# A change to a kernel

A Trainium2 kernel in Tile for eight cores. Each change is traced through the code before it is run; then its result is given, and at the end why.

## The reference

~~~python
import math
import jax, jax.numpy as jnp
from jax import lax
import numpy as np
D_MODEL = 1024
BATCH = 1
SEQ = 512
DEPTH = 1
CHUNK = 64
SSD_DIM = D_MODEL
SSD_HEAD_DIM = 64
SSD_HEADS = SSD_DIM // SSD_HEAD_DIM
SSD_NGROUPS = 2
SSD_STATE = 128
SSD_CONV = 4
POOL_DIM = D_MODEL
POOL_WINDOWS = (2, 4, 8, 16)
POOL_GROUPS = len(POOL_WINDOWS)
POOL_GROUP_DIM = POOL_DIM // POOL_GROUPS
MIX_DIM = SSD_DIM + POOL_DIM
CONV_DIM = SSD_DIM + 2 * SSD_NGROUPS * SSD_STATE
IN_DIM = SSD_DIM + CONV_DIM + SSD_HEADS + POOL_DIM
D_FF = 2816
NORM_EPS = 1e-6
kernel_name = "hybrid_ssd_pool_macaron_block"
def rms_norm(x, g):
    xf = x.astype(jnp.float32)
    y = xf * lax.rsqrt(jnp.mean(xf * xf, axis=-1, keepdims=True) + NORM_EPS)
    return (y * g.astype(jnp.float32)).astype(x.dtype)
def swiglu(h, w_gate, w_up, w_down):
    return (jax.nn.silu(h @ w_gate) * (h @ w_up)) @ w_down
def causal_depthwise_conv(u, w, b):
    c = u.shape[-1]
    y = lax.conv_general_dilated(
        u, w.astype(u.dtype)[:, None, :], window_strides=(1,),
        padding=[(SSD_CONV - 1, 0)], dimension_numbers=('NWC', 'WIO', 'NWC'),
        feature_group_count=c)
    return y + b.astype(u.dtype)
def ssd_chunked_scan(xh, dt, A, Bh, Ch):
    b, s, h, p = xh.shape
    n = Bh.shape[-1]
    c = s // CHUNK
    X = (xh * dt[..., None]).reshape(b, c, CHUNK, h, p)
    Bc = Bh.reshape(b, c, CHUNK, h, n)
    Cc = Ch.reshape(b, c, CHUNK, h, n)
    A_cs = jnp.cumsum((dt * A).reshape(b, c, CHUNK, h).transpose(0, 3, 1, 2), axis=-1)
    causal = jnp.tril(jnp.ones((CHUNK, CHUNK), dtype=bool))
    L = jnp.exp(jnp.where(causal, A_cs[..., :, None] - A_cs[..., None, :], -jnp.inf))
    y_diag = jnp.einsum('bclhn,bcshn,bhcls,bcshp->bclhp', Cc, Bc, L, X)
    decay_states = jnp.exp(A_cs[..., -1:] - A_cs)
    states = jnp.einsum('bclhn,bhcl,bclhp->bchpn', Bc, decay_states, X)
    chunk_decay = jnp.exp(A_cs[..., -1])
    def step(carry, inp):
        st, dec = inp
        return dec[..., None, None] * carry + st, carry
    _, prev = lax.scan(step, jnp.zeros((b, h, p, n), jnp.float32),
                       (states.transpose(1, 0, 2, 3, 4), chunk_decay.transpose(2, 0, 1)))
    prev = prev.transpose(1, 0, 2, 3, 4)
    y_off = jnp.einsum('bclhn,bchpn,bhcl->bclhp', Cc, prev, jnp.exp(A_cs))
    return (y_diag + y_off).reshape(b, s, h, p)
def ssd_group(z, xbc, dt_raw, conv_w, conv_b, dt_bias, a_log, d_skip, ssd_norm):
    b, s, _ = z.shape
    xbc = jax.nn.silu(causal_depthwise_conv(xbc, conv_w, conv_b)).astype(jnp.float32)
    gn = SSD_NGROUPS * SSD_STATE
    xs = xbc[..., :SSD_DIM].reshape(b, s, SSD_HEADS, SSD_HEAD_DIM)
    rep = SSD_HEADS // SSD_NGROUPS
    Bh = jnp.repeat(xbc[..., SSD_DIM:SSD_DIM + gn].reshape(b, s, SSD_NGROUPS, SSD_STATE), rep, axis=2)
    Ch = jnp.repeat(xbc[..., SSD_DIM + gn:].reshape(b, s, SSD_NGROUPS, SSD_STATE), rep, axis=2)
    dt = jax.nn.softplus(dt_raw.astype(jnp.float32) + dt_bias.astype(jnp.float32))
    A = -jnp.exp(a_log.astype(jnp.float32))
    y = ssd_chunked_scan(xs, dt, A, Bh, Ch) + d_skip.astype(jnp.float32)[:, None] * xs
    yg = (y.reshape(b, s, SSD_DIM) * jax.nn.silu(z.astype(jnp.float32))).reshape(b, s, SSD_NGROUPS, -1)
    yg = yg * lax.rsqrt(jnp.mean(yg * yg, axis=-1, keepdims=True) + NORM_EPS)
    return (yg.reshape(b, s, SSD_DIM) * ssd_norm.astype(jnp.float32)).astype(z.dtype)
def multiscale_pool_group(u, pool_w, pool_scale):
    b, s, _ = u.shape
    uf = u.astype(jnp.float32).reshape(b, s, POOL_GROUPS, POOL_GROUP_DIM)
    csp = jnp.pad(jnp.cumsum(uf, axis=1), ((0, 0), (1, 0), (0, 0), (0, 0)))
    t = jnp.arange(s)
    outs = []
    for gi, win in enumerate(POOL_WINDOWS):
        cg = csp[:, :, gi]
        lo = jnp.pad(cg[:, :s + 1 - win], ((0, 0), (win - 1, 0), (0, 0)))
        cnt = jnp.minimum(t + 1, win).astype(jnp.float32)[None, :, None]
        outs.append((cg[:, 1:] - lo) / cnt - uf[:, :, gi])
    pooled = jnp.stack(outs, axis=2)
    y = jnp.einsum('bsgc,gcd->bsgd', pooled, pool_w.astype(jnp.float32)).reshape(b, s, POOL_DIM)
    return (y * pool_scale.astype(jnp.float32)).astype(u.dtype)
def setup_float32(seed: int = 0) -> dict:
    key = jax.random.key(0)
    ks = jax.random.split(key, 24)
    f32 = jnp.float32
    def nrm(k, shape, scale):
        return jax.random.normal(k, shape, f32) * scale
    def gain(k, shape):
        return 1.0 + 0.05 * jax.random.normal(k, shape, f32)
    L = DEPTH
    dt0 = jnp.exp(jax.random.uniform(ks[9], (L, SSD_HEADS), f32) * (math.log(0.1) - math.log(1e-3)) + math.log(1e-3))
    dt_bias = dt0 + jnp.log(-jnp.expm1(-dt0))
    return {
        "x": jax.random.normal(ks[0], (BATCH, SEQ, D_MODEL), f32),
        "ffn1_norm": gain(ks[1], (L, D_MODEL)),
        "ffn1_w_gate": nrm(ks[2], (L, D_MODEL, D_FF), D_MODEL ** -0.5),
        "ffn1_w_up": nrm(ks[3], (L, D_MODEL, D_FF), D_MODEL ** -0.5),
        "ffn1_w_down": nrm(ks[4], (L, D_FF, D_MODEL), D_FF ** -0.5),
        "mix_norm": gain(ks[5], (L, D_MODEL)),
        "w_in": nrm(ks[6], (L, D_MODEL, IN_DIM), D_MODEL ** -0.5),
        "conv_w": nrm(ks[7], (L, SSD_CONV, CONV_DIM), SSD_CONV ** -0.5),
        "conv_b": nrm(ks[8], (L, CONV_DIM), 0.02),
        "dt_bias": dt_bias,
        "a_log": jnp.log(jax.random.uniform(ks[10], (L, SSD_HEADS), f32, 1.0, 16.0)),
        "d_skip": gain(ks[11], (L, SSD_HEADS)),
        "ssd_norm": gain(ks[12], (L, SSD_DIM)),
        "pool_w": nrm(ks[13], (L, POOL_GROUPS, POOL_GROUP_DIM, POOL_GROUP_DIM), POOL_GROUP_DIM ** -0.5),
        "pool_scale": gain(ks[14], (L, POOL_DIM)),
        "w_out": nrm(ks[15], (L, MIX_DIM, D_MODEL), MIX_DIM ** -0.5),
        "ffn2_norm": gain(ks[16], (L, D_MODEL)),
        "ffn2_w_gate": nrm(ks[17], (L, D_MODEL, D_FF), D_MODEL ** -0.5),
        "ffn2_w_up": nrm(ks[18], (L, D_MODEL, D_FF), D_MODEL ** -0.5),
        "ffn2_w_down": nrm(ks[19], (L, D_FF, D_MODEL), D_FF ** -0.5),
        "final_norm": gain(ks[20], (D_MODEL,)),
    }
def reference_float32(x, ffn1_norm, ffn1_w_gate, ffn1_w_up, ffn1_w_down, mix_norm, w_in, conv_w, conv_b,
              dt_bias, a_log, d_skip, ssd_norm, pool_w, pool_scale, w_out, ffn2_norm,
              ffn2_w_gate, ffn2_w_up, ffn2_w_down, final_norm):
    for i in range(DEPTH):
        x = x + 0.5 * swiglu(rms_norm(x, ffn1_norm[i]), ffn1_w_gate[i], ffn1_w_up[i], ffn1_w_down[i])
        h = rms_norm(x, mix_norm[i])
        proj = h @ w_in[i]
        o1 = SSD_DIM
        o2 = o1 + CONV_DIM
        o3 = o2 + SSD_HEADS
        z, xbc, dt_raw, u = proj[..., :o1], proj[..., o1:o2], proj[..., o2:o3], proj[..., o3:]
        y_ssd = ssd_group(z, xbc, dt_raw, conv_w[i], conv_b[i], dt_bias[i], a_log[i], d_skip[i], ssd_norm[i])
        y_pool = multiscale_pool_group(u, pool_w[i], pool_scale[i])
        x = x + jnp.concatenate([y_ssd, y_pool], axis=-1) @ w_out[i]
        x = x + 0.5 * swiglu(rms_norm(x, ffn2_norm[i]), ffn2_w_gate[i], ffn2_w_up[i], ffn2_w_down[i])
    return rms_norm(x, final_norm)
_drawn_inputs = setup_float32
def setup_float32(seed=0):
    import zlib
    import numpy as np
    out = dict(_drawn_inputs(seed))
    spreads = {}
    factors = {'conv_b': 4.047, 'ffn2_norm': 3.817}
    for name, (base, spread) in spreads.items():
        noise = np.random.default_rng([zlib.crc32(name.encode()), seed]).standard_normal(out[name].shape)
        drawn = base * np.exp(spread * noise) if base else spread * noise
        out[name] = __import__('jax').numpy.asarray(drawn.astype(out[name].dtype))
    for name, factor in factors.items():
        out[name] = (out[name] * factor).astype(out[name].dtype)
    return out
def setup_inputs():
    return {k: jnp.asarray(v).astype(jnp.bfloat16) for k, v in setup_float32(0).items()}
def reference(**inputs):
    out = reference_float32(**{k: v.astype(jnp.float32) for k, v in inputs.items()})
    return jax.tree.map(lambda v: v.astype(jnp.bfloat16), out)
~~~

## The kernel

This version passes the check below. Parts that the changes do not touch are left out, as marked.

~~~python
import numpy as np
import ml_dtypes
import concourse.bass as bass
from concourse.masks import make_identity
from concourse import mybir
AF = mybir.ActivationFunctionType
ALU = mybir.AluOpType
AX = mybir.AxisListType
BF = mybir.dt.bfloat16
F32 = mybir.dt.float32
GROUPS = [list(range(8))]
NH = 2
S = 512
D = 1024
TH = S // NH
T = TH // 8
Q = 128 // T
DW = D // Q
KQ = DW // 128
NT = TH // 128
NB = TH // 64
FF = 352
FT = [(0, 128), (128, 128), (256, 96)]
EPS = 1e-6
# ... lines 25 to 41 left out
    pair = (p[:, None] % T) == (p[None, :] % T)
# ... lines 43 to 56 left out
def kernel(tc, ins, outs):
# ... lines 58 to 70 left out
    ):
        def W(shape, dt, name, tag=None):
            return wp.tile(shape, dt, name=name, tag=tag or name)
        def K(shape, dt, tag, bufs=2):
            return kp.tile(shape, dt, name=tag, tag=tag, bufs=bufs)
        def PM():
            return pm.tile([128, 512], F32, name="mm", tag="mm")
        def PS():
            return psm.tile([128, 512], F32, name="sm", tag="sm")
        def PX():
            return pxp.tile([128, 512], F32, name="px", tag="px")
        def PY():
            return pyp_.tile([128, 512], F32, name="py", tag="py")
        DATA = mybir.DependencyInfo(mybir.DependencyClass.Sync, mybir.DependencyReason.DATA)
# ... lines 85 to 87 left out
        dma = nc.sync.dma_start
        chain = []
        gate = [None]
        def cdma(depth=3, **kw):
            d = nc.sync.dma_start(**kw)
            if gate[0] is not None:
                tc.add_manual_dep(d.ins, gate[0].name, DATA, reason="pace loads")
            if len(chain) >= depth:
                tc.add_manual_dep(d.ins, chain[-depth].name, DATA, reason="pace loads")
            chain.append(d.ins)
            return d
        def kview(ap):
            return ap.rearrange("(k p) c -> p k c", p=128)
        xt = [W([128, D], BF, f"xt{i}") for i in range(4)]
        wg1 = W([128, 8, FF], BF, "wg1")
# ... lines 103 to 105 left out
        wgv = kview(ins["ffn1_w_gate"][0])
# ... lines 107 to 111 left out
        epsc = W([128, 1], F32, "epsc")
# ... lines 113 to 115 left out
        first_ = W([128, 1], F32, "first")
        nc.scalar.activation(first_[:], epsc[:], AF.Tanh)
        ones_bf = W([128, 128], BF, "ones_bf")
        nc.vector.memset(ones_bf[:], 1.0)
        def xload(i):
            h, il = divmod(i, NT)
            rows = x[h * TH:(h + 1) * TH, :].rearrange("(s i a) c -> i s a c", s=8, i=NT)
            dma(out=xt[i][:], in_=rows[il])
        prow_ = [0]
        def prows(ap, n, eng=nc.sync):
            eng.dma_start(out=prm[prow_[0]:prow_[0] + n, :], in_=ap)
            prow_[0] += n
        xload(0)
        xload(1)
        for k in (0, 4):
            dma(out=wg1[:, k:k + 4], in_=wgv[:, k:k + 4])
        for k in (0, 4):
            dma(out=wu1[:, k:k + 4], in_=wuv[:, k:k + 4])
        xload(2)
        xload(3)
        wd1 = W([128, 3, D], BF, "wd1")
        dma(out=wd1[:, 0:2, :], in_=ins["ffn1_w_down"][0][0:256, :].rearrange("(j p) d -> p j d", p=128))
        dma(out=wd1[0:96, 2, :], in_=ins["ffn1_w_down"][0][256:352, :])
        dma(out=rest[:], in_=c_rest[:, :])
        wiv = kview(ins["w_in"][0])
        offs = {"B": 2048 + grp * 128, "C": 2304 + grp * 128, "x": 1024 + pid * 128,
                "z": pid * 128, "u": 2576 + pid * 128}
        win = {nm: W([128, 8, 130 if nm == "u" else 128], BF, f"win{nm}") for nm in offs}
        def load_win(nm):
            cdma(out=win[nm][:, :, 0:128], in_=wiv[:, :, bass.ds(offs[nm], 128)])
        load_win("u")
        for nm, eng in (("mix_norm", nc.scalar), ("ffn2_norm", nc.scalar), ("ssd_norm", nc.sync),
                        ("pool_scale", nc.sync)):
# ... lines 149 to 167 left out
        wg2 = W([128, 8, FF], BF, "wg2", "wg1")
        wu2 = W([128, 8, FF], BF, "wu2", "wu1")
        wd2 = W([128, 3, D], BF, "wd2", "wd1")
        gf = W([128, DW], BF, "gf")
        def load_wo(*cs):
            for c in cs:
                for k in range(c * 2, c * 2 + 2):
                    cdma(out=wo[:, k, :], in_=wov[:, k, :])
        def loads1(after):
            gate[0] = after
            load_win("z")
# ... lines 179 to 181 left out
            load_wo(4, 5)
        def loads2(after):
            gate[0] = after
            load_wo(6, 7, 0, 1, 2, 3)
        def loads3(after):
            gate[0] = after
            wgv2 = kview(ins["ffn2_w_gate"][0])
# ... lines 189 to 199 left out
        onesf = W([128, 128], F32, "onesf")
# ... lines 201 to 208 left out
        pair = W([128, 128], F32, "pair")
# ... lines 210 to 218 left out
        for n, pn in enumerate(("dt_bias", "a_log")):
            nc.gpsimd.dma_start(out=hv[:, n, :], in_=ins[pn][0:1, :].to_broadcast([128, 2]))
        for hh in range(2):
            nc.gpsimd.dma_start(out=dsk[hh * 64:(hh + 1) * 64, :],
                                in_=ins["d_skip"][0:1, hh:hh + 1].to_broadcast([64, 1]))
        cv = W([128, 55], F32, "cv")
        def load_cols(src, n, c0):
            pt = PS()[:, 0:n]
            nc.tensor.matmul(pt, lhsT=src[:], rhs=ident[0:n, 0:n], start=True, stop=True)
            nc.vector.tensor_copy(cv[:, c0:c0 + n], pt)
        g1, gm, g3, gs, gp = (cv[:, 8 * n:8 * n + 8] for n in range(5))
        cwc = lambda n, k: cv[:, 40 + n * 4 + k:41 + n * 4 + k]
        cbc = lambda n: cv[:, 52 + n:53 + n]
        I32 = mybir.dt.int32
        epsr = W([128, 2 * T], F32, "epsr")
        nc.gpsimd.memset(epsr[:], 2048 * EPS / 128)
        mhalf = W([128, 2], F32, "mhalf")
        nc.gpsimd.memset(mhalf[:], -0.5)
        def rsqrt(x_, n=1, scale=1.0, eps=0.0):
            xs = K([128, n], F32, f"rq_x{n}", 3)
            y = K([128, n], F32, f"rq_y{n}", 4)
            (nc.gpsimd if eps else nc.vector).tensor_scalar(xs[:], x_, scale, eps, ALU.mult, ALU.add)
            nc.gpsimd.tensor_tensor(y[:], xs[:], mhalf[:, 0:n], ALU.pow)
            return y
        xT = [W([128, 8, TH], BF, f"xT{h}") for h in range(NH)]
        rcol = [W([128, NT], F32, f"rcol{h}") for h in range(NH)]
        rrow = [W([128, TH], F32, f"rrow{h}") for h in range(NH)]
        def s0t(i):
            h, il = divmod(i, NT)
            for hf in range(2):
                pt = (PM() if h == 0 else PS() if il else PY() if hf else PX()).rearrange("p (k t) -> p k t", k=4)
                for k in range(4):
                    kt = hf * 4 + k
                    nc.tensor.matmul(pt[:, k, :], lhsT=xt[i][:, kt * 128:(kt + 1) * 128], rhs=ident[:],
                                     start=True, stop=True)
                if hf == 0:
                    nc.vector.tensor_tensor(
                        xT[h][:, 0:4, il * 128:(il + 1) * 128], pt,
                        g1[:, 0:4].unsqueeze(2).to_broadcast([128, 4, 128]), ALU.mult)
                else:
                    for k in range(4):
                        nc.scalar.activation(xT[h][:, 4 + k, il * 128:(il + 1) * 128], pt[:, k, :], AF.Copy,
                                             scale=g1[:, 4 + k:5 + k])
        def s0s(i, on_act, after=None):
            ss = K([128, 1], F32, "ss", 4)
            junk = K([128, D], BF, f"junk{int(on_act)}", 1)
            if on_act:
                nc.scalar.activation(junk[:], xt[i][:], AF.Square, accum_out=ss[:])
            else:
                d = nc.vector.tensor_tensor_reduce(out=junk[:], in0=xt[i][:], in1=xt[i][:], op0=ALU.mult, op1=ALU.add,
                                                   scale=1.0, scalar=0.0, accum_out=ss[:])
                if after is not None:
                    tc.add_manual_dep(d.ins, after.name, DATA, reason="order")
            return ss
        def s0n(h, sss):
            dg = K([128, TH], BF, "dg")
            for il in range(NT):
                y = rsqrt(sss[il][:], 1, 1.0, D * EPS)
                self_last[0] = nc.vector.tensor_scalar(dg[:, il * 128:(il + 1) * 128], ident32[:], y[:], None, ALU.mult).ins
                nc.gpsimd.tensor_scalar(rcol[h][:, il:il + 1], y[:], 32.0, None, ALU.mult)
            return dg
        def s0r(h, dg):
            pt = PS()[:, 0:TH]
            nc.tensor.matmul(pt, lhsT=ones_bf[:], rhs=dg[:], start=True, stop=True)
            nc.scalar.copy(rrow[h][:], pt)
        dest = {}
        ham = W([128, 17, 8 * T], BF, "ham")
        nc.gpsimd.memset(ham[:, 0], 0.0)
        hamv = ham.rearrange("p r (k t) -> p r k t", k=8)
        core = nc.tensor.partition_id()
# ... lines 289 to 301 left out
        class Exchange:
            def __init__(self):
                self.sem = cc.sems[turn[0] % len(cc.sems)]
                turn[0] += 1
                self.inc, self.dsts = 0, []
# ... lines 307 to 309 left out
            def done(self):
                cc.wait_inc(self.sem, self.inc, acquire=self.dsts)
        def exchange(kind, dst, src, pat):
            ex = Exchange()
            ex.send(kind, dst, src, pat)
            ex.done()
            return dst
        def warm(n):
            pt = PS()
            for _ in range(n):
                nc.tensor.matmul(pt[:, 0:128], lhsT=ones_bf[:], rhs=ones_bf[:], start=True, stop=True,
                                 skip_group_check=True)
        class FFN:
            def __init__(self, h, f, rhs_of, wg, wu, wd, raw=False):
                self.h, self.f, self.rhs, self.w, self.wd, self.raw = h, f, rhs_of, (wg, wu), wd, raw
                self.banks, self.sg, self.hid = {}, {}, {}
            def mm(self, j, gu):
                if j != 1:
                    self.banks[j // 2, gu] = PM()
                f0, fs = FT[j]
                o = (j % 2) * TH
                for k in range(8):
                    mm_ = nc.tensor.matmul(self.banks[j // 2, gu][0:fs, o:o + TH], lhsT=self.w[gu][:, k, f0:f0 + fs],
                                           rhs=self.rhs(k), start=(k == 0), stop=(k == 7), skip_group_check=True)
                self_last[0] = mm_.ins
            def view(self, b, gu):
                n, fs = (2, 128) if b == 0 else (1, 96)
                return n, fs, self.banks[b, gu][0:fs, 0:n * TH]
            def evg(self, b):
                n, fs, v = self.view(b, 0)
                if self.raw:
                    gr = K([128, n * TH], F32, f"gr{n}", 1)
                    nc.vector.tensor_tensor(
                        gr[0:fs].rearrange("f (n t) -> f n t", n=n), v.rearrange("f (n t) -> f n t", n=n),
                        rrow[self.h][0:fs].unsqueeze(1).to_broadcast([fs, n, TH]), ALU.mult)
                    v = gr[0:fs]
                th = K([128, n * TH], BF, f"th{n}")
                nc.scalar.activation(th[0:fs], v, AF.Tanh, scale=0.5)
                self.sg[b] = (th, v)
            def evs(self, b):
                n, fs, _ = self.view(b, 0)
                th, v = self.sg[b]
                self.sg[b] = K([128, n * TH], BF, f"sg{n}")
                nc.vector.scalar_tensor_tensor(self.sg[b][0:fs], th[0:fs], 1.0, v, ALU.add, ALU.mult)
            def evu(self, b):
                n, fs, v = self.view(b, 1)
                hj = K([128, n * TH], BF, f"hid{n}")
                nc.vector.tensor_tensor(hj[0:fs], self.sg[b][0:fs], v, ALU.mult)
                for m in range(n):
                    self.hid[b * 2 + m] = hj[:, m * TH:(m + 1) * TH]
            def down(self, i, between=None):
                pb = K([128, D], BF, "pb", 3)
                pd = [PM(), PM()]
                for js in ((0, 1), (2,)):
                    if between and js == (2,):
                        between()
                    for n in range(2):
                        for j in js:
                            fs = FT[j][1]
                            nc.tensor.matmul(pd[n][:], lhsT=self.hid[j][0:fs, i * 128:(i + 1) * 128],
                                             rhs=self.wd[0:fs, j, n * 512:(n + 1) * 512], start=(j == 0),
                                             stop=(j == 2), skip_group_check=True)
                if self.raw:
                    rc = rcol[self.h][:, i:i + 1]
                    nc.scalar.activation(pb[:, 0:512], pd[0][:], AF.Copy, scale=rc)
                    nc.vector.tensor_scalar(pb[:, 512:1024], pd[1][:], rc, None, ALU.mult)
                else:
                    nc.scalar.copy(pb[:, 0:512], pd[0][:])
                    nc.vector.tensor_copy(pb[:, 512:1024], pd[1][:])
                if i == 0:
                    self.ex = Exchange()
                self.ex.send("rearrange", dest[f"rb{self.f}{self.h}{i}"], pb, "R (S a) f -> S (R a) f")
                if i == NT - 1:
                    self.ex.done()
# ... lines 384 to 399 left out
        def red(f, h, residual, tiles=range(NT), px=None):
            if px is None:
                px = PX()[:, 0:DW]
                nc.tensor.matmul(px, lhsT=ident[:], rhs=residual, start=True, stop=False, skip_group_check=True)
            for i in tiles:
                for q in range(Q):
                    mm = nc.tensor.matmul(px[q * T:(q + 1) * T, :], lhsT=sel[:, i, :],
                                          rhs=dest[f"rb{f}{h}{i}"][:, q * DW:(q + 1) * DW],
                                          start=False, stop=(i == NT - 1), skip_group_check=True)
            self_last[0] = mm.ins
            return px
        self_last = [None]
        def sumsq(px):
            junk = K([128, DW], BF, "junk2", 1)
            ss = K([128, 1], F32, "ss2")
            nc.scalar.activation(junk[:], px, AF.Square, accum_out=ss[:])
            return ss
        def row_rstd(ss, scale=1.0):
            pt = PS()[:, 0:1]
            nc.tensor.matmul(pt, lhsT=onesf[:], rhs=epsc[:], start=True, stop=False)
            nc.tensor.matmul(pt, lhsT=pair[:], rhs=ss[:], start=False, stop=True)
            return rsqrt(pt, 1, scale)
        def split(h, px):
            xb = K([128, DW], BF, "xb")
            nc.vector.tensor_copy(xb[:], px)
            return xb
        def nr1(ss):
            r = row_rstd(ss)
            def rest_():
                dg = K([128, 128], BF, "dg2")
                nc.vector.tensor_scalar(dg[:], ident32[:], r[:], None, ALU.mult)
                return dg
            return rest_
        def nr2(xb, dg, g, name):
            dg = dg()
            pt = PS()[:, 0:KQ * 128].rearrange("p (k q t) -> p k q t", k=KQ, q=Q)
            for k in range(KQ):
                nc.tensor.matmul(pt[:, k, :, :], lhsT=xb[:, k * 128:(k + 1) * 128], rhs=dg[:], start=True, stop=True)
            hs = K([128, 8 * T], BF, "hs")
            hsv = hs.rearrange("p (q k t) -> p k q t", q=Q, k=KQ)
            gv = g.rearrange("p (q k) -> p k q", q=Q)
            for k in range(KQ):
                nc.vector.tensor_tensor(hsv[:, k], pt[:, k], gv[:, k].unsqueeze(2).to_broadcast([128, Q, T]), ALU.mult)
            ha = exchange("repeat", dest[f"ha{name}"], hs, "R p f -> S p R f")
            return ha.rearrange("p r (k t) -> p r k t", k=8)
# ... lines 445 to 462 left out
        def diags():
            for k in range(4):
                nc.scalar.activation(cdiag[:, 0, k, :], ident[:], AF.Copy, scale=cwh[:, k:k + 1])
            nc.scalar.activation(Ddiag[:], ident[:], AF.Copy, scale=dskf[:])
        usb = [W([128, 128], BF, f"usb{i}") for i in range(4)]
        sz = [W([128, TH], BF, f"sz{h}") for h in range(NH)]
# ... lines 469 to 474 left out
        class Mixer:
            def __init__(self, h, ha):
                self.h, self.ha, self.t0, self.g0 = h, ha, h * TH, h * NT
                self.Gs, self.Ms = {}, {}
# ... lines 479 to 531 left out
            def dt2(self):
                prow = PM().rearrange("p (h t) -> p h t", h=2)
                for hh in range(2):
                    for j in range(NT):
                        for s in range(2):
                            nc.tensor.matmul(prow[:, hh, j * 128:TH],
                                             lhsT=dhl[:, s, self.g0 + j, hh:hh + 1].to_broadcast([128, 128]),
                                             rhs=tri1[:, 0:TH - j * 128], start=(j == 0 and s == 0),
                                             stop=(j == NT - 1 and s == 1), skip_group_check=True)
                self.row = K([128, 2, TH], F32, "row")
                nc.scalar.copy(self.row[:], prow)
                self.cm = K([128, 2, NT, 128], F32, "cm")
                for i in range(NT):
                    nc.gpsimd.tensor_tensor(self.cm[:, :, i, :], self.row[:, :, i * 128:(i + 1) * 128],
                                            maskp.unsqueeze(1).to_broadcast([128, 2, 128]), ALU.add)
# ... lines 547 to 555 left out
            def bc2(self):
                pc = PM()[:, 0:128].rearrange("p (n t) -> p n t", n=2)
                for n in range(2):
                    for k in range(4):
                        nc.tensor.matmul(pc[:, n, :], lhsT=cdiag[:, 1 + n, k, :], rhs=self.pbc[:, n, 29 + k:93 + k],
                                         start=(k == 0), stop=(k == 3), skip_group_check=True)
                self.pc = pc
            def bc3(self):
                pc = self.pc
                th = K([128, 2, 64], BF, "thb")
                bcs = K([128, 2, 64], BF, "bcs")
                for n in range(2):
                    nc.scalar.activation(th[:, n, :], pc[:, n, :], AF.Tanh, bias=cbh[:, 1 + n:2 + n])
                nc.vector.tensor_scalar(th[:], th[:], 1.0, None, ALU.add)
                for n in range(2):
                    nc.vector.scalar_tensor_tensor(bcs[:, n, :], pc[:, n, :], cbh[:, 1 + n:2 + n],
                                                   th[:, n, :], ALU.add, ALU.mult)
                exchange("repeat", dest[f"bc{self.h}"], bcs, "R p n f -> S p n R f")
            def proj(self, nm):
                p_ = PM()[:, 0:TH]
                pv = p_.rearrange("p (r t) -> p r t", r=8)
                for k in range(8):
                    nc.tensor.matmul(pv, lhsT=win[nm][:, k, :], rhs=self.ha[:, :, k, :], start=(k == 0),
                                     stop=(k == 7))
                if nm == "z":
                    tz = K([128, TH], BF, "tz")
                    nc.scalar.activation(tz[:], p_, AF.Tanh, scale=0.5)
                    self.z = lambda: nc.vector.scalar_tensor_tensor(sz[self.h][:], tz[:], 1.0, p_, ALU.add, ALU.mult)
                else:
                    nc.vector.tensor_copy(pre["x"][:, 3 + self.t0:3 + self.t0 + TH], p_)
            def conv(self):
                t0 = self.t0
                pc = PM()[:, 0:TH]
                for k in range(4):
                    nc.tensor.matmul(pc, lhsT=cdiag[:, 0, k, :], rhs=pre["x"][:, t0 + k:t0 + k + TH],
                                     start=(k == 0), stop=(k == 3))
                th = K([128, TH], BF, "thc")
                nc.scalar.activation(th[:], pc, AF.Tanh, bias=cbh[:, 0:1])
                self.cx = pc, th
            def conv2(self):
                t0 = self.t0
                pc, th = self.cx
                nc.vector.tensor_scalar(th[:], th[:], 1.0, None, ALU.add)
                nc.vector.scalar_tensor_tensor(act["x"][:, t0:t0 + TH], pc, cbh[:, 0:1], th[:], ALU.add, ALU.mult)
            def xt(self):
                t0, g0 = self.t0, self.g0
                ptx = PM()[:, 0:NT * 128].rearrange("p (i c) -> p i c", i=NT)
                for i in range(NT):
                    nc.tensor.matmul(ptx[:, i, :], lhsT=act["x"][:, t0 + i * 128:t0 + (i + 1) * 128], rhs=ident[:],
                                     start=True, stop=True, skip_group_check=True)
                nc.vector.tensor_tensor(
                    Xd[:, g0:g0 + NT, :].rearrange("p i (h c) -> p i h c", h=2),
                    ptx.rearrange("p i (h c) -> p i h c", h=2),
                    dts[:, g0:g0 + NT, :].unsqueeze(3).to_broadcast([128, NT, 2, 64]), ALU.mult)
                self.py = PY()[:, 0:TH]
                nc.tensor.matmul(self.py, lhsT=Ddiag[:], rhs=act["x"][:, t0:t0 + TH], start=True, stop=False,
                                 skip_group_check=True)
            def G(self, j):
                t0, g0 = self.t0, self.g0
                c0 = max(0, j - g0) * 128
                w = TH - c0
                pg_ = PM()[:, 0:w]
                h, jl = divmod(j, NT)
                nc.tensor.matmul(pg_.rearrange("p (r t) -> p r t", t=64),
                                 lhsT=dest[f"bc{h}"][:, 0, bass.ds(group4 + jl * 2, 2), :].rearrange("p r t -> p (r t)"),
                                 rhs=dest[f"bc{self.h}"][:, 1, bass.ds(group4 + c0 // 64, w // 64), :],
                                 start=True, stop=True)
                E = K([128, 2, TH], BF, "E", 3)
                M = K([128, 2, TH], BF, "M", 3)
                for hh in range(2):
                    b_ = (ncx if j < g0 else ncs)[:, j, hh:hh + 1]
                    if j < g0:
                        nc.scalar.activation(E[:, hh, 0:w], self.row[:, hh, :], AF.Exp, bias=b_)
                    elif w > 128:
                        nc.scalar.activation(E[:, hh, 128:w], self.row[:, hh, c0 + 128:TH], AF.Exp, bias=b_)
                if j >= g0:
                    for hh in range(2):
                        nc.scalar.activation(E[:, hh, 0:128], self.cm[:, hh, j - g0, :], AF.Exp, bias=ncs[:, j, hh:hh + 1])
                self.Gs[j] = (E, pg_)
                self.Ms[j] = (M, c0, w)
            def M(self, j):
                (E, pg_), (M, c0, w) = self.Gs[j], self.Ms[j]
                nc.vector.tensor_tensor(M[:, :, 0:w], E[:, :, 0:w], pg_.unsqueeze(1).to_broadcast([128, 2, w]),
                                        ALU.mult)
            def Y(self, j):
                M, c0, w = self.Ms[j]
                for hh in range(2):
                    nc.tensor.matmul(self.py[hh * 64:(hh + 1) * 64, c0:TH], lhsT=Xd[:, j, hh * 64:(hh + 1) * 64],
                                     rhs=M[:, hh, 0:w], start=False, stop=(j == self.g0 + NT - 1),
                                     skip_group_check=True)
            def gate(self):
                yg = K([128, 8, T], BF, "yg")
                nc.vector.tensor_tensor(yg[:].rearrange("p r t -> p (r t)"), self.py, sz[self.h][:], ALU.mult)
                exchange("rearrange", dest[f"yr{self.h}"], yg, "R p S f -> S p R f")
            def rp1(self):
                pr = dest[f"pr{self.h}"]
                pyp = PS()[:, 0:8 * T].rearrange("p (k t) -> p k t", k=8)
                for g in range(4):
                    for dd in range(2):
                        for c in range(2):
                            nc.tensor.matmul(pyp[:, g * 2 + dd, :],
                                             lhsT=wpool[:, g * 2 + c, dd * 128:(dd + 1) * 128],
                                             rhs=pr[:, g * 2 + c, :], start=(c == 0), stop=(c == 1),
                                             skip_group_check=True)
                self.ypT = K([128, 8, T], BF, "ypT")
                self.yp = lambda: nc.vector.tensor_tensor(self.ypT[:], pyp, gp.unsqueeze(2).to_broadcast([128, 8, T]), ALU.mult)
            def wout(self, src, k0, last):
                for k in range(8):
                    for q in range(Q):
                        nc.tensor.matmul(self.px[q * T:(q + 1) * T, :], lhsT=src[:, k, :],
                                         rhs=wo[:, k0 + k, q * DW:(q + 1) * DW], start=False,
                                         stop=(last and k == 7), skip_group_check=True)
            def rp2(self):
                self.px = PX()[:, 0:DW]
                for k in range(8):
                    for q in range(Q):
                        nc.tensor.matmul(self.px[q * T:(q + 1) * T, :], lhsT=self.ypT[:, k, :],
                                         rhs=wo[:, 8 + k, q * DW:(q + 1) * DW], start=(k == 0), stop=(k == 7),
                                         skip_group_check=True)
# ... lines 675 to 677 left out
            def rs(self):
                yr = dest[f"yr{self.h}"]
                sq = K([128, 8, T], BF, "sq")
                ygg = K([128, 8, T], BF, "ygg")
                self.sqi = nc.vector.tensor_tensor(sq[:], yr[:], yr[:], ALU.mult).ins
                nc.gpsimd.tensor_tensor(ygg[:], yr[:], gsh[:].unsqueeze(2).to_broadcast([128, 8, T]), ALU.mult)
                self.sq, self.ygg = sq, ygg
            def rs2(self):
                sq, ygg = self.sq, self.ygg
                self.S = PM().rearrange("p (g c) -> p g c", g=2)
                ps_ = PS()[:, 0:2]
                def part(g):
                    for k in range(g * 4, g * 4 + 4):
                        for q in range(Q):
                            nc.tensor.matmul(self.S[q * T:(q + 1) * T, g, :], lhsT=ygg[:, k, :],
                                             rhs=wo[:, k, q * DW:(q + 1) * DW], start=(k % 4 == 0),
                                             stop=(k % 4 == 3), skip_group_check=True)
                nc.tensor.matmul(ps_, lhsT=onesf[:], rhs=epsr[:, 0:2], start=True, stop=False, skip_group_check=True)
                for k in range(8):
                    for q in range(Q):
                        nc.tensor.matmul(ps_[q * T:(q + 1) * T, k // 4:k // 4 + 1], lhsT=sq[:, k, :],
                                         rhs=ones_bf[:, 0:1], start=False, stop=(k % 4 == 3), skip_group_check=True)
                part(0)
                part(1)
                self.r = rsqrt(ps_, 2)
            def join(self):
                xs = K([128, DW], F32, "xs", 1)
                nc.vector.scalar_tensor_tensor(xs[:], self.S[:, 0], self.r[:, 0:1], self.xp[:], ALU.mult, ALU.add)
                xb = K([128, DW], BF, "xb")
                nc.vector.scalar_tensor_tensor(xb[:], self.S[:, 1], self.r[:, 1:2], xs[:], ALU.mult, ALU.add)
                return xb
        def finish1(ss):
            r32 = row_rstd(ss, 1.0 / 1024)
            return r32
        def finish2(h, px, r32):
            ob = K([128, DW], BF, "ob")
            nc.vector.scalar_tensor_tensor(ob[:], px, r32[:], gf[:], ALU.mult, ALU.mult)
            oa = exchange("repeat", dest[f"oa{h}"], ob, "R p f -> S p R f")
            ov = out[0].rearrange("(h r t) (q f) -> h q t r f", h=NH, r=8, q=Q)
            for q in range(Q):
                eng = nc.scalar if h == 1 and q % 2 else nc.sync
                eng.dma_start(out=ov[h, q], in_=oa[q * T:(q + 1) * T])
        ET = mybir.EngineType
        with (
            tc.collective(replica_groups=GROUPS, shared_outs=[t[:] for t in dest.values()], sems=8) as cc,
            tc.manual_schedule(engines={ET.PE, ET.Activation, ET.Pool, ET.DVE}),
        ):
            warm(22)
            load_cols(prm0, 8, 0)
            s0t(0)
            warm(4)
            s0t(1)
            dg = s0n(0, [s0s(0, True), s0s(1, False)])
            A = FFN(0, "a", lambda k: xT[0][:, k, :], wg1, wu1, wd1, True)
            B = FFN(1, "a", lambda k: xT[1][:, k, :], wg1, wu1, wd1, True)
            A.mm(0, 0)
            A.mm(1, 0)
            A.mm(2, 0)
            A.mm(0, 1)
            ss2 = s0s(2, True)
            s0r(0, dg)
            s0t(2)
            A.evg(0)
            A.mm(1, 1)
            A.evg(1)
            s0t(3)
            A.evs(0)
            A.mm(2, 1)
            A.evu(0)
            A.evs(1)
# ... lines 748 to 752 left out
            A.down(1)
            B.mm(1, 0)
            loads1(self_last[0])
            s0r(1, dg)
            params()
            B.evg(0)
            B.mm(0, 1)
            B.evs(0)
            B.mm(1, 1)
            B.evu(0)
            pxA = red("a", 0, xres[0][:])
            ssA = sumsq(pxA)
            xbA = split(0, pxA)
            B.mm(2, 0)
            dgA = nr1(ssA)
            B.evg(1)
            B.mm(2, 1)
            loads2(self_last[0])
            B.evs(1)
            haA = nr2(xbA, dgA, gm, "m0")
            B.evu(1)
            diags()
            B.down(0)
            B.down(1)
            MA = Mixer(0, haA)
            MA.bc1()
            MA.u()
            loads3(self_last[0])
            MA.soft()
            MA.proj("x")
            pxB = red("a", 1, xres[1][:])
            ssB = sumsq(pxB)
            MA.pool()
            MA.bc2()
            MA.dt1()
            dgB = nr1(ssB)
            MA.bc3()
            xbB = split(1, pxB)
            MA.dt2()
            MA.conv()
            haB = nr2(xbB, dgB, gm, "m1")
            MA.conv2()
            MA.proj("z")
            MA.rp1()
            MA.G(0)
            MA.G(1)
            MA.yp()
            MA.xt()
            MA.M(0)
            MA.z()
            MA.M(1)
            MA.rp2()
            MA.Y(0)
            MA.Y(1)
            MA.gate()
            MA.rp3(xbA)
            MB = Mixer(1, haB)
            MB.bc1()
            MB.u()
            MA.rs()
            MB.soft()
            MB.proj("x")
            MA.rs2()
            MB.pool()
            MB.bc2()
            MB.bc3()
            MB.dt1()
            MB.dt2()
            xbA = MA.join()
            ssA = sumsq(xbA[:])
            MB.conv()
            MB.rp1()
            dgA = nr1(ssA)
            MB.conv2()
            MB.yp()
            MB.G(0)
            MB.G(1)
            MB.proj("z")
            haA = nr2(xbA, dgA, g3, "f0")
            A = FFN(0, "b", lambda k: haA[:, :, k, :].rearrange("p s (i a) -> p i s a", i=NT), wg2, wu2, wd2)
            MB.xt()
            MB.M(0)
            MB.M(1)
            MB.z()
            MB.rp2()
            MB.G(2)
            MB.G(3)
            MB.M(2)
            MB.M(3)
            MB.Y(0)
            MB.Y(1)
            MB.Y(2)
            MB.Y(3)
            MB.gate()
            MB.rp3(xbB)
            A.mm(0, 0)
            A.mm(1, 0)
            MB.rs()
            A.evg(0)
            A.evs(0)
            A.mm(0, 1)
            MB.rs2()
            A.mm(1, 1)
            xbB = MB.join()
            ssB = sumsq(xbB[:])
# ... lines 858 to 867 left out
            B = FFN(1, "b", lambda k: haB[:, :, k, :].rearrange("p s (i a) -> p i s a", i=NT), wg2, wu2, wd2)
            B.mm(0, 0)
            B.mm(1, 0)
            B.evg(0)
            B.evs(0)
            B.mm(0, 1)
            pxA = red("b", 0, xbA[:])
            ssA = sumsq(pxA)
            B.mm(1, 1)
            B.evu(0)
            r32 = finish1(ssA)
            B.mm(2, 0)
            B.evg(1)
            B.evs(1)
            B.mm(2, 1)
            B.evu(1)
            finish2(0, pxA, r32)
            B.down(0)
            B.down_last(1)
            root = K([128, 1], F32, "root")
            nc.scalar.activation(root[:], epsc[:], AF.Sqrt)
            warm(8)
            pxB = red("b", 1, xbB[:])
            ssB = sumsq(pxB)
            pt = PS()[:, 0:1]
            nc.tensor.matmul(pt, lhsT=onesf[:], rhs=epsc[:], start=True, stop=False)
            nc.tensor.matmul(pt, lhsT=pair[:], rhs=ssB[:], start=False, stop=True)
            root = K([128, 1], F32, "root")
            nc.scalar.activation(root[:], pt, AF.Sqrt, scale=1.0 / D)
            r32 = K([128, 1], F32, "r32")
            nc.vector.reciprocal(r32[:], root[:])
            finish2(1, pxB, r32)
~~~

## The check

Each version is built for the chip and then run in the instruction-level simulator with its race detector on. The run must end, and the outputs must be finite and agree with the reference within bounds. A version can fail by a data race, a semaphore race, a deadlock, NaN or inf, wrong values, a read of memory that it has not written, or a refusal by the build. The simulator fills memory that was never written with NaN and refuses most reads of bytes that still belong to an earlier tile. Tile gives a tile its slot at its first write; tiles of one tag take their slots in the order in which the code first writes them, while other ready work may be reordered; a deadlock over slots is found when the kernel is built. The race detector takes semaphore waits and drains, with what follows from them, as order. Queue order serves between TensorE's matmuls and transposes, except in the row-tile case below; on another engine it does not order a compute instruction's write after an earlier compute instruction's read, whatever the distance. It also counts as data races, when nothing orders them, two engines on one PSUM bank and 32-partition quadrant, reads included; two matmuls from different row tiles of one tiling mode into one bank and quadrant; and two Pool instructions in which different Q7 cores both read or both write the same 16 partitions, the cores being counted from each operand's start partition. A wait on an engine's compute instruction covers its earlier compute instructions. Most reads of SBUF or PSUM bytes last written under another tensor's name are refused, padding included.

## Change 1, to the kernel above

~~~diff
--- before.py
+++ after.py
@@ -127,8 +127,8 @@
             prow_[0] += n
         xload(0)
         xload(1)
-        for k in (0, 4):
-            dma(out=wg1[:, k:k + 4], in_=wgv[:, k:k + 4])
+        for k in range(0, 8, 2):
+            dma(out=wg1[:, k:k + 2], in_=wgv[:, k:k + 2])
         for k in (0, 4):
             dma(out=wu1[:, k:k + 4], in_=wuv[:, k:k + 4])
         xload(2)
@@ -230,14 +230,12 @@
         cwc = lambda n, k: cv[:, 40 + n * 4 + k:41 + n * 4 + k]
         cbc = lambda n: cv[:, 52 + n:53 + n]
         I32 = mybir.dt.int32
-        epsr = W([128, 2 * T], F32, "epsr")
-        nc.gpsimd.memset(epsr[:], 2048 * EPS / 128)
         mhalf = W([128, 2], F32, "mhalf")
         nc.gpsimd.memset(mhalf[:], -0.5)
-        def rsqrt(x_, n=1, scale=1.0, eps=0.0):
+        def rsqrt(x_, n=1, scale=1.0, eps=0.0, sbuf=False):
             xs = K([128, n], F32, f"rq_x{n}", 3)
             y = K([128, n], F32, f"rq_y{n}", 4)
-            (nc.gpsimd if eps else nc.vector).tensor_scalar(xs[:], x_, scale, eps, ALU.mult, ALU.add)
+            (nc.gpsimd if sbuf else nc.vector).tensor_scalar(xs[:], x_, scale, eps, ALU.mult, ALU.add)
             nc.gpsimd.tensor_tensor(y[:], xs[:], mhalf[:, 0:n], ALU.pow)
             return y
         xT = [W([128, 8, TH], BF, f"xT{h}") for h in range(NH)]
@@ -273,7 +271,7 @@
         def s0n(h, sss):
             dg = K([128, TH], BF, "dg")
             for il in range(NT):
-                y = rsqrt(sss[il][:], 1, 1.0, D * EPS)
+                y = rsqrt(sss[il][:], 1, 1.0, D * EPS, True)
                 self_last[0] = nc.vector.tensor_scalar(dg[:, il * 128:(il + 1) * 128], ident32[:], y[:], None, ALU.mult).ins
                 nc.gpsimd.tensor_scalar(rcol[h][:, il:il + 1], y[:], 32.0, None, ALU.mult)
             return dg
@@ -323,12 +321,12 @@
             def __init__(self, h, f, rhs_of, wg, wu, wd, raw=False):
                 self.h, self.f, self.rhs, self.w, self.wd, self.raw = h, f, rhs_of, (wg, wu), wd, raw
                 self.banks, self.sg, self.hid = {}, {}, {}
-            def mm(self, j, gu):
-                if j != 1:
+            def mm(self, j, gu, k0=0, k1=8):
+                if j != 1 and k0 == 0:
                     self.banks[j // 2, gu] = PM()
                 f0, fs = FT[j]
                 o = (j % 2) * TH
-                for k in range(8):
+                for k in range(k0, k1):
                     mm_ = nc.tensor.matmul(self.banks[j // 2, gu][0:fs, o:o + TH], lhsT=self.w[gu][:, k, f0:f0 + fs],
                                            rhs=self.rhs(k), start=(k == 0), stop=(k == 7), skip_group_check=True)
                 self_last[0] = mm_.ins
@@ -416,9 +414,8 @@
             return ss
         def row_rstd(ss, scale=1.0):
             pt = PS()[:, 0:1]
-            nc.tensor.matmul(pt, lhsT=onesf[:], rhs=epsc[:], start=True, stop=False)
-            nc.tensor.matmul(pt, lhsT=pair[:], rhs=ss[:], start=False, stop=True)
-            return rsqrt(pt, 1, scale)
+            nc.tensor.matmul(pt, lhsT=pair[:], rhs=ss[:], start=True, stop=True)
+            return rsqrt(pt, 1, scale, scale * D * EPS)
         def split(h, px):
             xb = K([128, DW], BF, "xb")
             nc.vector.tensor_copy(xb[:], px)
@@ -579,8 +576,7 @@
                                      stop=(k == 7))
                 if nm == "z":
                     tz = K([128, TH], BF, "tz")
-                    nc.scalar.activation(tz[:], p_, AF.Tanh, scale=0.5)
-                    self.z = lambda: nc.vector.scalar_tensor_tensor(sz[self.h][:], tz[:], 1.0, p_, ALU.add, ALU.mult)
+                    self.tz = tz, p_
                 else:
                     nc.vector.tensor_copy(pre["x"][:, 3 + self.t0:3 + self.t0 + TH], p_)
             def conv(self):
@@ -620,7 +616,12 @@
                                  lhsT=dest[f"bc{h}"][:, 0, bass.ds(group4 + jl * 2, 2), :].rearrange("p r t -> p (r t)"),
                                  rhs=dest[f"bc{self.h}"][:, 1, bass.ds(group4 + c0 // 64, w // 64), :],
                                  start=True, stop=True)
-                E = K([128, 2, TH], BF, "E", 3)
+                self.Gs[j] = pg_
+            def E(self, j):
+                t0, g0 = self.t0, self.g0
+                c0 = max(0, j - g0) * 128
+                w = TH - c0
+                E = K([128, 2, TH], BF, "E", 4)
                 M = K([128, 2, TH], BF, "M", 3)
                 for hh in range(2):
                     b_ = (ncx if j < g0 else ncs)[:, j, hh:hh + 1]
@@ -631,14 +632,13 @@
                 if j >= g0:
                     for hh in range(2):
                         nc.scalar.activation(E[:, hh, 0:128], self.cm[:, hh, j - g0, :], AF.Exp, bias=ncs[:, j, hh:hh + 1])
-                self.Gs[j] = (E, pg_)
-                self.Ms[j] = (M, c0, w)
+                self.Ms[j] = (E, M, c0, w)
             def M(self, j):
-                (E, pg_), (M, c0, w) = self.Gs[j], self.Ms[j]
+                pg_, (E, M, c0, w) = self.Gs[j], self.Ms[j]
                 nc.vector.tensor_tensor(M[:, :, 0:w], E[:, :, 0:w], pg_.unsqueeze(1).to_broadcast([128, 2, w]),
                                         ALU.mult)
             def Y(self, j):
-                M, c0, w = self.Ms[j]
+                _, M, c0, w = self.Ms[j]
                 for hh in range(2):
                     nc.tensor.matmul(self.py[hh * 64:(hh + 1) * 64, c0:TH], lhsT=Xd[:, j, hh * 64:(hh + 1) * 64],
                                      rhs=M[:, hh, 0:w], start=False, stop=(j == self.g0 + NT - 1),
@@ -647,6 +647,12 @@
                 yg = K([128, 8, T], BF, "yg")
                 nc.vector.tensor_tensor(yg[:].rearrange("p r t -> p (r t)"), self.py, sz[self.h][:], ALU.mult)
                 exchange("rearrange", dest[f"yr{self.h}"], yg, "R p S f -> S p R f")
+            def tanhz(self):
+                tz, p_ = self.tz
+                nc.scalar.activation(tz[:], p_, AF.Tanh, scale=0.5)
+            def z(self):
+                tz, p_ = self.tz
+                nc.vector.scalar_tensor_tensor(sz[self.h][:], tz[:], 1.0, p_, ALU.add, ALU.mult)
             def rp1(self):
                 pr = dest[f"pr{self.h}"]
                 pyp = PS()[:, 0:8 * T].rearrange("p (k t) -> p k t", k=8)
@@ -692,14 +698,13 @@
                             nc.tensor.matmul(self.S[q * T:(q + 1) * T, g, :], lhsT=ygg[:, k, :],
                                              rhs=wo[:, k, q * DW:(q + 1) * DW], start=(k % 4 == 0),
                                              stop=(k % 4 == 3), skip_group_check=True)
-                nc.tensor.matmul(ps_, lhsT=onesf[:], rhs=epsr[:, 0:2], start=True, stop=False, skip_group_check=True)
                 for k in range(8):
                     for q in range(Q):
                         nc.tensor.matmul(ps_[q * T:(q + 1) * T, k // 4:k // 4 + 1], lhsT=sq[:, k, :],
-                                         rhs=ones_bf[:, 0:1], start=False, stop=(k % 4 == 3), skip_group_check=True)
+                                         rhs=ones_bf[:, 0:1], start=(k % 4 == 0), stop=(k % 4 == 3), skip_group_check=True)
                 part(0)
                 part(1)
-                self.r = rsqrt(ps_, 2)
+                self.r = rsqrt(ps_, 2, 1.0, 2048 * EPS)
             def join(self):
                 xs = K([128, DW], F32, "xs", 1)
                 nc.vector.scalar_tensor_tensor(xs[:], self.S[:, 0], self.r[:, 0:1], self.xp[:], ALU.mult, ALU.add)
@@ -714,9 +719,13 @@
             nc.vector.scalar_tensor_tensor(ob[:], px, r32[:], gf[:], ALU.mult, ALU.mult)
             oa = exchange("repeat", dest[f"oa{h}"], ob, "R p f -> S p R f")
             ov = out[0].rearrange("(h r t) (q f) -> h q t r f", h=NH, r=8, q=Q)
-            for q in range(Q):
-                eng = nc.scalar if h == 1 and q % 2 else nc.sync
-                eng.dma_start(out=ov[h, q], in_=oa[q * T:(q + 1) * T])
+            def store(after=None):
+                for q in range(Q):
+                    eng = nc.scalar if h == 1 and q % 2 else nc.sync
+                    d = eng.dma_start(out=ov[h, q], in_=oa[q * T:(q + 1) * T])
+                    if after is not None:
+                        tc.add_manual_dep(d.ins, after.name, DATA, reason="after the last exchange")
+            return store
         ET = mybir.EngineType
         with (
             tc.collective(replica_groups=GROUPS, shared_outs=[t[:] for t in dest.values()], sems=8) as cc,
@@ -725,14 +734,13 @@
             warm(22)
             load_cols(prm0, 8, 0)
             s0t(0)
-            warm(4)
             s0t(1)
             dg = s0n(0, [s0s(0, True), s0s(1, False)])
             A = FFN(0, "a", lambda k: xT[0][:, k, :], wg1, wu1, wd1, True)
             B = FFN(1, "a", lambda k: xT[1][:, k, :], wg1, wu1, wd1, True)
-            A.mm(0, 0)
-            A.mm(1, 0)
-            A.mm(2, 0)
+            for k in range(0, 8, 2):
+                for j in range(3):
+                    A.mm(j, 0, k, k + 2)
             A.mm(0, 1)
             ss2 = s0s(2, True)
             s0r(0, dg)
@@ -763,13 +771,15 @@
             pxA = red("a", 0, xres[0][:])
             ssA = sumsq(pxA)
             xbA = split(0, pxA)
-            B.mm(2, 0)
+            B.mm(2, 0, 0, 4)
             dgA = nr1(ssA)
+            B.mm(2, 0, 4, 8)
             B.evg(1)
-            B.mm(2, 1)
+            B.mm(2, 1, 0, 4)
             loads2(self_last[0])
+            haA = nr2(xbA, dgA, gm, "m0")
             B.evs(1)
-            haA = nr2(xbA, dgA, gm, "m0")
+            B.mm(2, 1, 4, 8)
             B.evu(1)
             diags()
             B.down(0)
@@ -790,17 +800,20 @@
             xbB = split(1, pxB)
             MA.dt2()
             MA.conv()
+            MA.E(0)
+            MA.E(1)
             haB = nr2(xbB, dgB, gm, "m1")
+            MA.rp1()
+            MA.yp()
             MA.conv2()
             MA.proj("z")
-            MA.rp1()
+            MA.tanhz()
             MA.G(0)
             MA.G(1)
-            MA.yp()
+            MA.M(0)
             MA.xt()
-            MA.M(0)
+            MA.M(1)
             MA.z()
-            MA.M(1)
             MA.rp2()
             MA.Y(0)
             MA.Y(1)
@@ -815,30 +828,35 @@
             MA.rs2()
             MB.pool()
             MB.bc2()
+            xbA = MA.join()
             MB.bc3()
+            ssA = sumsq(xbA[:])
             MB.dt1()
             MB.dt2()
-            xbA = MA.join()
-            ssA = sumsq(xbA[:])
+            dgA = nr1(ssA)
             MB.conv()
+            MB.E(0)
+            MB.E(1)
             MB.rp1()
-            dgA = nr1(ssA)
+            MB.yp()
+            haA = nr2(xbA, dgA, g3, "f0")
+            A = FFN(0, "b", lambda k: haA[:, :, k, :].rearrange("p s (i a) -> p i s a", i=NT), wg2, wu2, wd2)
             MB.conv2()
-            MB.yp()
             MB.G(0)
             MB.G(1)
+            MB.E(2)
+            MB.E(3)
+            MB.M(0)
             MB.proj("z")
-            haA = nr2(xbA, dgA, g3, "f0")
-            A = FFN(0, "b", lambda k: haA[:, :, k, :].rearrange("p s (i a) -> p i s a", i=NT), wg2, wu2, wd2)
+            MB.tanhz()
             MB.xt()
-            MB.M(0)
             MB.M(1)
-            MB.z()
-            MB.rp2()
             MB.G(2)
             MB.G(3)
             MB.M(2)
+            MB.rp2()
             MB.M(3)
+            MB.z()
             MB.Y(0)
             MB.Y(1)
             MB.Y(2)
@@ -878,16 +896,17 @@
             r32 = finish1(ssA)
             B.mm(2, 0)
             B.evg(1)
+            store0 = finish2(0, pxA, r32)
             B.evs(1)
             B.mm(2, 1)
             B.evu(1)
-            finish2(0, pxA, r32)
             B.down(0)
             B.down_last(1)
             root = K([128, 1], F32, "root")
             nc.scalar.activation(root[:], epsc[:], AF.Sqrt)
             warm(8)
             pxB = red("b", 1, xbB[:])
+            store0(self_last[0])
             ssB = sumsq(pxB)
             pt = PS()[:, 0:1]
             nc.tensor.matmul(pt, lhsT=onesf[:], rhs=epsc[:], start=True, stop=False)
@@ -896,4 +915,4 @@
             nc.scalar.activation(root[:], pt, AF.Sqrt, scale=1.0 / D)
             r32 = K([128, 1], F32, "r32")
             nc.vector.reciprocal(r32[:], root[:])
-            finish2(1, pxB, r32)
+            finish2(1, pxB, r32)()
~~~

### Trace

1. Hunks in order.
   - `wg1` load: four DMAs of two k-slices instead of two of four.
   - `epsr` removed; `rsqrt` gets `sbuf`, which picks Pool or VectorE for the first op; `s0n` passes True.
   - `FFN.mm` gets `k0, k1`; `PM()` is called only at `k0 == 0`.
   - `row_rstd`: the `onesf`/`epsc` matmul goes, eps moves into `rsqrt`.
   - `proj`/`tanhz`/`z`: the z tanh is split off from the projection.
   - `G` split into `G` (tag "mm") and `E` (tags "E", now 4 slots, and "M").
   - `rs2`: the eps matmul goes, `start=(k % 4 == 0)`.
   - `finish2` returns `store`, with an optional manual dependency.
   - Schedule: `warm(4)` gone; A's first gate matmuls interleaved over j; B.mm(2, ·) cut at k=4; mixer calls, `join`, `rp1`, `finish2(0)` moved.

2. Loads. `range(0, 8, 2)` gives slices 0:2, 2:4, 4:6, 6:8, so all of `wg1` is written once, under its own name. The matmuls at k read slices covered by these writes, and Tile tracks the dependency. Closed.

3. Does the new `rsqrt` ever send PSUM to Pool? The callers with PSUM input are `row_rstd` (`rsqrt(pt, 1, scale, scale * D * EPS)`) and `rs2` (`rsqrt(ps_, 2, 1.0, 2048 * EPS)`). Both leave `sbuf=False`, so VectorE reads the bank. `s0n` passes the SBUF tile `ss` with True. The `pow` on Pool reads `xs`, in SBUF. Legal. The values for `rs2`: the removed matmul summed 128 rows of 2048·EPS/128, which is 2048·EPS, equal to the new constant. For `row_rstd`, `epsc` is filled in omitted lines; scale·(sum + D·EPS) is the shape that the final Sqrt with `scale=1.0 / D` implies, and the new constant fits it.

4. `rs2` flags. S=512, NH=2 gives TH=256, T=32, Q=4. Each q writes its own 32-partition quadrant, in column k//4. k=0 starts column 0 in quadrant q; k=1..3 add; k=4 starts column 1 and clears the written bits of the bank in that quadrant, column 0 included. Is column 0 still open then? No: its last matmul was k=3, and a clear leaves the data. Closed by the k-outer loop.

5. The split `mm`, where one j is alone in its bank. `B.mm(2, 0, 0, 4)` allocates `banks[1, 0]`, and `B.mm(2, 0, 4, 8)` continues without `start`. Between them comes `nr1`'s matmul, in a PS bank, so nothing clears the bits of `banks[1, 0]`. `B.mm(2, 1, ·)` is the same, with `nr2` in PS between its halves. Closed.

6. The split `mm` with two j in one bank: `for k in range(0, 8, 2): for j in range(3): A.mm(j, 0, k, k + 2)`. Since `j // 2` is 0 for j=0 and j=1, both write `banks[0, 0]`: j=0 at columns 0–255, j=1 at `o = 256`, columns 256–511. A PM tile is 512 fp32, one 2 KiB bank. Both have fs=128, so all four quadrants. Does the second group's `start` hurt the first? First trip, k=0: j=0 issues k=0 with start (bits of 0–255 set, data = P0), then k=1 adds (P0+P1). Then j=1 issues k=0 with `start=True`. The Trainium skill's PSUM page states that such a matmul clears the written bits over the whole 2 KiB bank in the quadrants written, not merely over its own columns, and that a group still open there then overwrites at its next matmul. So columns 0–255 now have clear bits, with P0+P1 as data.

7. Second trip, k=2: j=0 issues k=2 with `start=False`. The bits at 0–255 are clear, so it writes P2 over P0+P1 and sets the bits; k=3 gives P2+P3. j=1 at k=2 has its bits set and adds properly. Trip k=4 adds to both. Last trip, k=6: j=0 ends with P2+…+P7, j=1 with P0+…+P7. j=2 sits in `banks[1, 0]` and is complete. The old order finished all eight k of j=0 before j=1's start, so there the clear cost nothing. TensorE runs matmuls in program order, so this loss occurs on every run; `skip_group_check=True` is on the matmul.

8. Effect: for the first 256 tokens, 128 of each core's 352 gate columns lack a quarter of the 1024-deep contraction. `evg(0)` reads the bank, and tanh and the product with the up half carry the error into `down`, the residual, the mixer and FFN2, whose `ffn2_norm` is scaled by 3.817. A gate without a quarter of its variance is off by about half of its standard deviation. The values stay finite, since real partial products are in the bank.

9. `E` before `G`. `E(0)`, `E(1)` read `self.row` and `self.cm`, written in `dt2`, which comes before them; `ncs` and `ncx` come from omitted lines (`dt1` and others), and `dt1` is still earlier. `M(j)` unpacks `pg_` and `(E, M, c0, w)`, and `Y` unpacks four: shapes agree. E with 4 slots covers MB's E(0)–E(3). M has 3: M(3) waits for Y(0), which on PE follows G(3) and `rp2` and needs only M(0), so there is no cycle.

10. PM slots in MB: z, xt, G(0), G(1) may be live together; G(2) then needs M(0)'s release and G(3) `xt`'s, both earlier on VectorE in code order. The earlier version also had z, G(0), G(1) and xt live in MA. `tanhz` and `z` read the same `p_`, kept live until `z`, which precedes `gate`. No wait points backwards.

11. `store0(self_last[0])` adds a wait on `red("b", 1)`'s last matmul; PE's red needs B's exchange, not the store. `finish2(0)` still precedes B.down's Exchange, so the exchange order is unchanged; `send` is omitted. `finish2(1, …)()` does store. The E growth of 1 KiB less epsr's 256 bytes is small.

12. Ranking: the cleared bits in steps 6–7 are certain on every schedule, raise no error, and give finite values. Nothing else found is open. Forecast: the run ends and the outputs disagree with the reference.

Verdict before the run: it gives wrong values (chance of passing: 4 in 100).

### Result

The version gave wrong values.

~~~text
AssertionError: relative error 1.022118e-01 > 2e-2
assert 0.10221178955030462 < 0.02
~~~

## Trying a fix

Steps 6 and 7 found it: the relative error 0.1022 against 2e-2 fits gate columns of j=0 that lost k=0 and k=1 to j=1's start in `banks[0, 0]`. The repair must leave the shared bank one start, issued by j=0, and keep the interleaving.

~~~diff
--- before.py
+++ after.py
@@ -329,5 +329,5 @@
                 for k in range(k0, k1):
                     mm_ = nc.tensor.matmul(self.banks[j // 2, gu][0:fs, o:o + TH], lhsT=self.w[gu][:, k, f0:f0 + fs],
-                                           rhs=self.rhs(k), start=(k == 0), stop=(k == 7), skip_group_check=True)
+                                           rhs=self.rhs(k), start=(k == 0 and j != 1), stop=(k == 7), skip_group_check=True)
                 self_last[0] = mm_.ins
             def view(self, b, gu):
~~~

The start of j=0 clears the whole bank's bits, so the k=0 matmul of j=1 overwrites columns 256 to 511 and later ones add; columns 0 to 255 keep all eight products. Each printed j=1 call follows j=0 in its bank, over the same quadrants; left-out calls likely do too. Slots and space stay unchanged. The risk is a second fault in the moved schedule that the value error hid; it appears small. Chance of passing: 87 in 100.

The patched version passed the check.

The pass confirms that j=1's start caused the wrong values; the patched version was not run on a chip. It cures the fault and keeps the interleaving. "The repair must leave the shared bank one start" is too strong: a separate bank for j=1 would serve too. Every j=1 call now depends on an earlier j=0 start in its bank; for `B.mm(1, 0)` that call is left out, but `mm` makes the shared `banks[0, gu]` entry only in a j=0 call with `k0 == 0`, and the same call issues the start, so in this code no j=1 call can come first.

## Why change 1 failed

The deciding rule is in the Trainium skill's PSUM page: a matmul with the start flag clears the written bits of the whole 2 KiB bank in every quadrant that it writes, and keeps the data. Before the change, all eight k of j=0 were issued before j=1 started, and that order protected these lines. A chip would lose the same terms without any error, by the same page.

The trace in hindsight. Steps 6 and 7 decided it and hold, as do step 8's 128 of 352 columns and quarter of the contraction. Step 3 leaned on the left-out fill of `epsc`, and step 10 on the left-out number of "mm" slots. The patched version differs only in the `start` expression, so the doubts over the `ps_` column clears, the E and M slots and the store dependency are settled for this check in the simulator; a small error in eps could still pass its bound. The trace named no second fault, and the run showed none.

To carry over. When a loop over k is cut and interleaved over output tiles, check which tiles share a PSUM bank and quadrant: only the first matmul issued there may carry the start flag while another group in it is still open.
